# A change to a kernel

A Trainium2 kernel in raw Bass for eight cores. Each change is traced through the code before it is run; then its result is given, and at the end why.

## The inputs

From the reference program:

~~~python
D_MODEL = 1024
BATCH = 4
SEQ = 4096
DEPTH = 2
CHUNK = 64
CONV_WIDTH = 3
D_CONV = 1024
D_GMLP = 1024
GMLP_BLOCK = 128
N_GROUPS_GMLP = 8
D_POOL = 1024
POOL_WINDOWS = (2, 4, 8, 16)
POOL_GROUP = D_POOL // len(POOL_WINDOWS)
N_BRANCHES = 3
D_FF = 2816
D_IN = 3 * D_CONV + 2 * D_GMLP + D_POOL + N_BRANCHES * D_MODEL
ALPHA = (2 * DEPTH) ** 0.25
BETA = (8 * DEPTH) ** -0.25
LN_EPS = 1e-5
kernel_name = "hybrid_conv_gmlp_pool_deepnorm_adaln"
def setup_inputs(seed: int = 0) -> dict:
    key = jax.random.key(seed)
    ks = jax.random.split(key, 26)
    f32 = jnp.float32
    def nrm(k, shape, s):
        return jax.random.normal(k, shape, f32) * s
    L = DEPTH
    w_in_scale = D_MODEL ** -0.5
    return {
        "x": nrm(ks[0], (BATCH, SEQ, D_MODEL), 1.0),
        "c": nrm(ks[1], (BATCH, D_MODEL), 1.0),
        "w_ada": nrm(ks[2], (L, D_MODEL, 6 * D_MODEL), 0.5 * D_MODEL ** -0.5),
        "b_ada": nrm(ks[3], (L, 6 * D_MODEL), 0.02),
        "w_in": nrm(ks[4], (L, D_MODEL, D_IN), w_in_scale),
        "b_in": nrm(ks[5], (L, D_IN), 0.01),
        "conv_a": nrm(ks[6], (L, CONV_WIDTH, D_CONV), 0.5),
        "w_a_out": nrm(ks[7], (L, D_CONV, D_MODEL), D_CONV ** -0.5),
        "ln_v_g": 1.0 + nrm(ks[8], (L, D_GMLP), 0.02),
        "ln_v_b": nrm(ks[9], (L, D_GMLP), 0.02),
        "w_spatial": nrm(ks[10], (L, N_GROUPS_GMLP, GMLP_BLOCK, GMLP_BLOCK), 0.5 * GMLP_BLOCK ** -0.5),
        "b_spatial": 1.0 + nrm(ks[11], (L, N_GROUPS_GMLP, GMLP_BLOCK), 0.02),
        "w_b_out": nrm(ks[12], (L, D_GMLP, D_MODEL), D_GMLP ** -0.5),
        "w_pool": nrm(ks[13], (L, len(POOL_WINDOWS), POOL_GROUP, POOL_GROUP), POOL_GROUP ** -0.5),
        "pool_scale": 1.0 + nrm(ks[14], (L, D_POOL), 0.02),
        "w_o": nrm(ks[15], (L, D_MODEL, D_MODEL), BETA * D_MODEL ** -0.5),
        "ln1_g": 1.0 + nrm(ks[16], (L, D_MODEL), 0.02),
        "ln1_b": nrm(ks[17], (L, D_MODEL), 0.02),
        "w_up": nrm(ks[18], (L, D_MODEL, 2 * D_FF), w_in_scale),
        "b_up": nrm(ks[19], (L, 2 * D_FF), 0.01),
        "conv_ffn": nrm(ks[20], (L, CONV_WIDTH, D_FF), 0.5),
        "conv_ffn_b": nrm(ks[21], (L, D_FF), 0.01),
        "w_down": nrm(ks[22], (L, D_FF, D_MODEL), BETA * D_FF ** -0.5),
        "ln2_g": 1.0 + nrm(ks[23], (L, D_MODEL), 0.02),
        "ln2_b": nrm(ks[24], (L, D_MODEL), 0.02),
    }
~~~

## The kernel

This version passes the check below. Parts that the changes do not touch are left out, as marked.

~~~python
import numpy as np
from contextlib import ExitStack
import concourse.bass as bass
import concourse.mybir as mybir
from concourse.bass_utils import run_bass_kernel_spmd
F32 = mybir.dt.float32
BF16 = mybir.dt.bfloat16
AF = mybir.ActivationFunctionType
ALU = mybir.AluOpType
ESZ = {F32: 4, BF16: 2}
D = 1024
SEQ = 4096
NBATCH = 4
DEPTH = 2
DFF = 2816
NFC = DFF // 128
ALPHA = (2 * DEPTH) ** 0.25
EPS = 1e-5
POOL_W = (2, 4, 8, 16)
TT = 1152
TOK_IN = 2 * TT
TOK_OUT = 2048
LEAD = 16
ROWE = 1168
SEGE = 400
NW = 9
NROW = 5
NSEG = 8
NLN = 6
SLOT = 2048
V_BIN = 0
V_BADA = 72
V_CONVA = 120
V_LN1G = 144
V_LN1B = 152
V_LN2G = 160
V_LN2B = 168
V_BUP = 176
V_CONVF = 220
V_CONVFB = 286
V_LNVG = 308
V_LNVB = 316
NV = 324
# ... lines 44 to 46 left out
    def chunk(mat, cc, nk=8):
        for k in range(nk):
            blocks.append((mat, k, cc))
    def close():
        assert len(blocks) % 16 == 0
        for i in range(0, len(blocks), 16):
            plan.append(("B", blocks[i:i + 16]))
        del blocks[:]
# ... lines 55 to 84 left out
PLAN = slot_plan()
NPLAN = len(PLAN)
WHERE = {}
# ... lines 88 to 99 left out
    run = 1
# ... lines 101 to 112 left out
    if ap.tensor.name == "PS":
# ... lines 114 to 116 left out
    def __init__(self):
        self.tr = {}
# ... lines 119 to 154 left out
class Rec:
    def __init__(self, nc, es):
        self.nc = nc
        self.es = es
        self.engs = ["pe", "act", "dve", "pool", "sp"]
        self.sems = {}
        self.val = {}
        self.waited = {e: {} for e in self.engs}
        self.ops = {e: [] for e in self.engs}
        self.book = Book()
        self.pending = {e: ([], []) for e in self.engs}
        for e in self.engs:
            self.newsem(e)
    def newsem(self, name):
        self.sems[name] = self.es.enter_context(self.nc.semaphore("s_" + name))
        self.val[name] = 0
    def op(self, eng, fn, reads=(), writes=(), sem=None, inc=1, signal=True):
        rd = [spans(a) for a in reads]
        wr = [spans(a) for a in writes]
# ... lines 174 to 178 left out
        for s, v in need.items():
            if s == "pe" and eng == "pe":
                continue
            if self.waited[eng].get(s, 0) >= v:
                continue
            self.waited[eng][s] = v
# ... lines 185 to 200 left out
    def wait_all(self, eng, toks):
        waits = [(s, v) for s, v in toks if self.waited[eng].get(s, 0) < v]
        for s, v in waits:
            self.waited[eng][s] = v
        self.ops[eng].append((waits, None, None, 0))
    def replay(self, e, eng):
        for waits, fn, tok, inc in self.ops[eng]:
            for s, v in waits:
                e.wait_ge(self.sems[s], v)
            if fn is None:
                continue
            ins = fn(e)
            if tok is not None:
                ins.then_inc(self.sems[tok[0]], inc)
class Buf:
    def __init__(self, pool, dt):
        self.pool = pool
        self.dt = dt
        self.slot = None
        self.left = 0
        self.until = 0.0
    def base(self):
        ap = self.pool.aps[self.slot if self.slot is not None else 0]
        return ap if self.dt == F32 else ap.bitcast(self.dt)
    def __getitem__(self, key):
        return Ref(self, lambda b: b[key])
    def view(self, f):
        return Ref(self, f)
class Ref:
    def __init__(self, buf, f):
        self.buf = buf
        self.f = f
    def ap(self):
        return self.f(self.buf.base())
class Pool:
    def __init__(self, name, aps):
        self.name = name
        self.aps = aps
        self.free = [0.0] * len(aps)
        self.queue = []
        self.at = 0
def ap_of(x):
    return x.ap() if isinstance(x, Ref) else x
def where(x):
    name, iv = spans(ap_of(x))
    if isinstance(x, Ref):
        return ("buf", id(x.buf)), iv
    return name, iv
class Node:
    def __init__(self, eng, cost, emit, reads, writes, allocs, loose, dma):
        self.eng = eng
        self.cost = cost
        self.emit = emit
        self.reads = reads
        self.writes = writes
        self.allocs = allocs
        self.loose = loose
        self.dma = dma
        self.wait = 0
        self.nexts = []
        self.ready = 0.0
class Plan:
    def __init__(self):
        self.nodes = []
    def add(self, eng, cost, emit, reads=(), writes=(), allocs=(), loose=False, dma=0.0):
        n = Node(eng, cost, emit, list(reads), list(writes), list(allocs), loose, dma)
        for b in allocs:
            if not loose:
                b.pool.queue.append(b)
        self.nodes.append(n)
        return n
    def order(self):
        nodes = self.nodes
        book = Book()
        for i, n in enumerate(nodes):
            rd = [where(a) for a in n.reads]
            wr = [where(a) for a in n.writes]
            prev = {j for _, j in book.need(rd, wr) if j != i}
            prev |= {k for k, _ in book.need(rd, wr) if k != i}
            n.wait = len(prev)
            for j in prev:
                nodes[j].nexts.append(i)
            book.note(rd, wr, (i, i))
            bufs = {id(a.buf): a.buf for a in n.reads + n.writes if isinstance(a, Ref)}
            n.bufs = list(bufs.values())
            for b in n.bufs:
                b.left += 1
        engs = ["pe", "act", "dve", "pool", "sp"]
        clock = {e: 0.0 for e in engs}
        ready = {e: [] for e in engs}
        strict = [i for i, n in enumerate(nodes) if n.eng == "pe" and not n.loose]
        sat = 0
        line = 0.0
        for i, n in enumerate(nodes):
            if n.wait == 0:
                ready[n.eng].append(i)
        out = []
        while len(out) < len(nodes):
            best = None
            for e in engs:
                mine = None
                head = strict[sat] if sat < len(strict) else -1
                for i in ready[e]:
                    n = nodes[i]
                    if e == "pe" and not n.loose and i != head:
                        continue
                    t = max(n.ready, clock[e])
                    ok = all(b.slot is not None or b in n.allocs for b in n.bufs)
                    for b in n.allocs:
                        p = b.pool
                        if not n.loose and p.queue[p.at] is not b:
                            ok = False
                            break
                        t = max(t, min(p.free))
                    if not ok or t == float("inf"):
                        continue
                    key = (int(t * 8), i)
                    if mine is None or key < mine[0]:
                        mine = (key, t, i)
                if mine is not None and (best is None or mine[1] < best[1]):
                    best = mine
            assert best is not None, "no node can go: %d of %d" % (len(out), len(nodes))
            t, i = best[1], best[2]
            n = nodes[i]
            ready[n.eng].remove(i)
            if n.eng == "pe" and not n.loose:
                sat += 1
            for b in n.allocs:
                p = b.pool
                s = p.free.index(min(p.free))
                b.slot = s
                p.free[s] = float("inf")
                if not n.loose:
                    p.at += 1
            done = t + n.cost
            clock[n.eng] = done
            if n.dma:
                line = max(line, done) + n.dma
                done = line + 2.0
            for b in n.bufs:
                b.left -= 1
                b.until = max(b.until, done)
                if b.left == 0:
                    b.pool.free[b.slot] = b.until + 0.1
            for j in n.nexts:
                m = nodes[j]
                m.wait -= 1
                m.ready = max(m.ready, done + (0.0 if m.eng == n.eng else 0.12))
                if m.wait == 0:
                    ready[m.eng].append(j)
            out.append(n)
        return out
def thirds(lo, hi):
    n = hi - lo
    step = (-(-n // 3) + 1) // 2 * 2
    return [(lo, lo + step), (lo + step, lo + 2 * step), (lo + 2 * step, hi)]
def build_program():
    nc = bass.Bass("TRN2", target_bir_lowering=False)
    es = ExitStack()
    with es:
        def din(name, shape):
            return nc.dram_tensor(name, list(shape), F32, kind="ExternalInput").ap()
        xs = din("xs", [128, 8, TOK_IN])
        crow_d = din("crow", [128, D])
        mask_d = din("mask", [128, 1])
        corr_d = din("corr", [128, 4, 16])
        vecs_d = din("vecs", [128, DEPTH, NV])
        bv_d = din("bv", [DEPTH, 128, D])
        psc_d = din("psc", [DEPTH, 128, D])
        bsb_d = din("bsb", [DEPTH, 128, 8, 128])
        wsT_d = din("wsT", [128, DEPTH * 8 * 128])
        wpool_d = din("wpool", [DEPTH, 2, 128, D])
        wada_d = din("wada", [DEPTH, 48, 128, D])
        wstream = din("wstream", [DEPTH, NPLAN, 128, SLOT])
        y = nc.dram_tensor("y", [128, 8, TOK_OUT], F32, kind="ExternalOutput").ap()
        def sb(name, shape, dt):
            return es.enter_context(nc.sbuf_tensor(name, list(shape), dt))
        xT = sb("xT", [128, 8, TT], F32)
        hT = sb("hT", [128, 8, TT], BF16)
        big = sb("big", [128, 3 * 8 * TT], BF16)
        wsl = sb("wsl", [128, NW, SLOT // 2], F32)
        rows = sb("rows", [128, NROW, ROWE], F32)
        segs = sb("segs", [128, NSEG, SEGE], F32)
        lns = sb("lns", [128, NLN, SEGE], F32)
        vecs = sb("vecs_s", [128, DEPTH, NV], F32)
        ada = sb("ada", [128, DEPTH, 48], F32)
        der = sb("der", [128, DEPTH, 9, 8], F32)
        hb = sb("hb", [128, DEPTH, 24], F32)
        cvb = sb("cvb", [128, DEPTH, NFC], F32)
        mask = sb("mask_s", [128, 1], F32)
        corr = sb("corr_s", [128, 4, 16], F32)
        wsT = sb("wsT_s", [128, DEPTH, 8, 128], BF16)
        wpl = sb("wpl", [128, 8, 256], BF16)
        ones = sb("ones_s", [128, 128], BF16)
        prodcar = sb("prodcar", [128, DEPTH, 8, 2], F32)
        qcar = sb("qcar", [128, DEPTH, 8, LEAD], F32)
        afcar = sb("afcar", [128, DEPTH, NFC, 2], F32)
        stat = sb("stat", [128, 4, 16], F32)
        epsc = sb("epsc", [128, 1], F32)
        mhalf = sb("mhalf", [128, 1], F32)
        PS = es.enter_context(nc.psum_tensor("PS", [128, 8, 512], F32))
        preA = big[:, 0:8 * TT].rearrange("p (c t) -> p c t", c=8)
        preB = big[:, 8 * TT:16 * TT].rearrange("p (c t) -> p c t", c=8)
        tok = big[:, 16 * TT:16 * TT + 9 * D].rearrange("p (b f) -> p b f", b=9)
        mbf = big[:, 16 * TT:24 * TT].rearrange("p (c t) -> p c t", c=8)
        fT = big[:, 0:NFC * TT].rearrange("p (c t) -> p c t", c=NFC)
        p_ps = Pool("ps", [PS[:, i, :] for i in range(8)])
        p_w = Pool("w", [wsl[:, i, :] for i in range(NW)])
        p_row = Pool("row", [rows[:, i, :] for i in range(NROW)])
        p_seg = Pool("seg", [segs[:, i, :] for i in range(NSEG)])
        p_ln = Pool("ln", [lns[:, i, :] for i in range(NLN)])
        R = Rec(nc, es)
        P = Plan()
        for i in range(NW):
            R.newsem("w%d" % i)
        for i in range(NROW):
            R.newsem("r%d" % i)
        for n in ["x%d" % i for i in range(6)] + ["y%d" % i for i in range(3)]:
            R.newsem(n)
        def simple(eng, cost, call, reads, writes, allocs):
            def emit():
                R.op(eng, call, reads=[ap_of(a) for a in reads], writes=[ap_of(a) for a in writes])
            P.add(eng, cost, emit, reads, writes, allocs)
        def size(x):
            n = 1
            for _, c in ap_of(x).ap[1:]:
                n *= c
            return n
        def act(out, in_, func, bias=0.0, scale=1.0, new=()):
            rd = [in_] + [a for a in (bias, scale) if not isinstance(a, float)]
            simple("act", 0.22 + 0.00084 * size(in_),
                   lambda e: e.activation(out=ap_of(out), in_=ap_of(in_), func=func,
                                          bias=ap_of(bias) if not isinstance(bias, float) else bias,
                                          scale=ap_of(scale) if not isinstance(scale, float) else scale),
                   rd, [out], new)
        def vcost(n, rate=1.042):
            return 0.13 + 0.001 * rate * n
        def tt(out, a, b, op, new=(), eng="dve"):
            cost = vcost(size(a)) if eng == "dve" else 0.25 + 0.0022 * size(a)
            simple(eng, cost, lambda e: e.tensor_tensor(out=ap_of(out), in0=ap_of(a), in1=ap_of(b), op=op),
                   [a, b], [out], new)
        def ts(out, a, s1, op0, s2=None, op1=None, new=()):
            rd = [a] + [x for x in (s1, s2) if x is not None and not isinstance(x, float)]
            def call(e):
                v1 = ap_of(s1) if not isinstance(s1, float) else s1
                if op1 is None:
                    return e.tensor_scalar(out=ap_of(out), in0=ap_of(a), scalar1=v1, scalar2=None, op0=op0)
                v2 = ap_of(s2) if not isinstance(s2, float) else s2
                return e.tensor_scalar(out=ap_of(out), in0=ap_of(a), scalar1=v1, scalar2=v2, op0=op0, op1=op1)
            simple("dve", vcost(size(a), 0.8), call, rd, [out], new)
        def stt(out, a, s, b, op0, op1, new=()):
            rd = [a, b] + ([] if isinstance(s, float) else [s])
            simple("dve", vcost(size(a)),
                   lambda e: e.scalar_tensor_tensor(out=ap_of(out), in0=ap_of(a),
                                                    scalar=s if isinstance(s, float) else ap_of(s),
                                                    in1=ap_of(b), op0=op0, op1=op1),
                   rd, [out], new)
        def cp(out, a, new=()):
            simple("dve", vcost(size(a), 0.6), lambda e: e.tensor_copy(out=ap_of(out), in_=ap_of(a)), [a], [out], new)
        def mset(out, v):
            simple("dve", vcost(size(out)), lambda e: e.memset(ap_of(out), v), [], [out], ())
        def pe(mms, new=(), loose=False):
            def emit():
                for i, (o, l, r, st, sp_) in enumerate(mms):
                    oa, la, ra = ap_of(o), ap_of(l), ap_of(r)
                    R.op("pe", lambda e, oa=oa, la=la, ra=ra, st=st, sp_=sp_: e.matmul(oa, la, ra, start=st, stop=sp_),
                         reads=(la, ra), writes=(oa,), signal=i == len(mms) - 1)
            cost = sum(max(0.1, 0.0025 + size(m[2]) / 2400.0) for m in mms)
            outs = {id(m[0]): m[0] for m in mms}
            P.add("pe", cost, emit, [x for m in mms for x in (m[1], m[2])], list(outs.values()), new, loose)
        def dma(eng, out, in_, sem, nbytes, reads=(), writes=(), new=(), cost=None):
            def emit():
                name = sem() if callable(sem) else sem
                R.op(eng, lambda e: e.dma_start(out=ap_of(out), in_=ap_of(in_)),
                     reads=[ap_of(a) for a in reads], writes=[ap_of(a) for a in writes], sem=name, inc=16)
            P.add(eng, cost or (1.0 if eng == "pool" else 0.6), emit, reads, writes, new, dma=nbytes / 290e3)
        def V(l, col, n=1):
            return vecs[:, l, col:col + n]
        loaded = {}
        def slot_of(l, run, i):
            key = (l, run, i)
            if key not in loaded:
                b = Buf(p_w, BF16)
                loaded[key] = b
                dst = b[:, 0:SLOT]
                dma("pool", dst, wstream[l, i], lambda b=b: "w%d" % b.slot, 128 * SLOT * 4, writes=[dst], new=[b])
            return loaded[key]
        def blk(l, run, mat, k, cc):
            i, q = WHERE[(mat, k, cc)]
            return slot_of(l, run, i)[:, q * 128:(q + 1) * 128]
        def row_load(src, dt=F32):
            b = Buf(p_row, dt)
            dst = b[:, 0:D]
            dma("sp", dst, src, lambda b=b: "r%d" % b.slot, 128 * D * 4, writes=[dst], new=[b])
            return b
        def bank():
            return Buf(p_ps, F32)
        def seg(dt=F32):
            return Buf(p_seg, dt)
        def proj(l, run, mat, cc, src, lo, hi, nk=8):
            b = bank()
            o = b[:, 0:hi - lo]
            pe([(o, blk(l, run, mat, k, cc), src[:, k, lo:hi], k == 0, k == nk - 1) for k in range(nk)], new=[b])
            return o
        nconst = [0]
        def const(eng, out, in_, nbytes):
            name = "c%d" % nconst[0]
            nconst[0] += 1
            R.newsem(name)
            dma(eng, out, in_, name, nbytes, writes=[out])
        crow = Buf(p_row, F32)
        dma("sp", crow[:, 0:D], crow_d, lambda: "r%d" % crow.slot, 128 * D * 4, writes=[crow[:, 0:D]], new=[crow])
        const("sp", vecs[:], vecs_d, 128 * DEPTH * NV * 4)
        const("sp", mask[:], mask_d, 512)
        const("sp", corr[:].rearrange("p a b -> p (a b)"), corr_d.rearrange("p a b -> p (a b)"), 128 * 256)
        for l in range(DEPTH):
            const("pool", wsT[:, l].rearrange("p b c -> p (b c)"), wsT_d[:, l * 1024:(l + 1) * 1024], 128 * 4096)
        mset(ones[:], 1.0)
        mset(epsc[:], EPS)
        mset(mhalf[:], -0.5)
        for l in range(DEPTH):
            simple("dve", 0.6, lambda e, l=l: e.memset(wsT[64:128, l, :, 0:64], 0.0), [], [wsT[:, l, :, :]], ())
        act(crow[:, 0:D], crow[:, 0:D], AF.Silu)
        def ada_chunk(l, k):
            w = row_load(wada_d[l, k])
            o = ada[:, l, k:k + 1]
            tt(w[:, 0:D], w[:, 0:D], crow[:, 0:D], ALU.mult)
            simple("act", 1.2, lambda e: e.activation(out=ap_of(w[:, 0:D]), in_=ap_of(w[:, 0:D]), func=AF.Identity,
                                                      bias=0.0, scale=1.0, accum_out=o),
                   [w[:, 0:D]], [w[:, 0:D], o], ())
        def ada_bias(l, k0, n):
            tt(ada[:, l, k0:k0 + n], ada[:, l, k0:k0 + n], V(l, V_BADA + k0, n), ALU.add)
        def der_in1(l):
            ada_bias(l, 0, 16)
            sh1, sc1 = ada[:, l, 0:8], ada[:, l, 8:16]
            if l == 0:
                ts(der[:, l, 0, :], sc1, 1.0, ALU.add)
                cp(der[:, l, 1, :], sh1)
            else:
                stt(der[:, l, 0, :], sc1, 1.0, V(l - 1, V_LN2G, 8), ALU.add, ALU.mult)
                stt(der[:, l, 1, :], sc1, 1.0, V(l - 1, V_LN2B, 8), ALU.add, ALU.mult)
                tt(der[:, l, 1, :], der[:, l, 1, :], sh1, ALU.add)
        def der_gate1(l):
            ada_bias(l, 16, 8)
            ts(der[:, l, 8, :], ada[:, l, 16:24], 0.5, ALU.mult)
        def der_in2(l):
            ada_bias(l, 24, 16)
            sh2, sc2 = ada[:, l, 24:32], ada[:, l, 32:40]
            stt(der[:, l, 2, :], sc2, 1.0, V(l, V_LN1G, 8), ALU.add, ALU.mult)
            stt(der[:, l, 3, :], sc2, 1.0, V(l, V_LN1B, 8), ALU.add, ALU.mult)
            tt(der[:, l, 3, :], der[:, l, 3, :], sh2, ALU.add)
        def der_res(l):
            ts(der[:, l, 4, :], V(l, V_LN1G, 8), ALPHA, ALU.mult)
            ts(der[:, l, 5, :], V(l, V_LN1B, 8), ALPHA, ALU.mult)
            ts(der[:, l, 6, :], V(l, V_LN2G, 8), ALPHA, ALU.mult)
            ts(der[:, l, 7, :], V(l, V_LN2B, 8), ALPHA, ALU.mult)
            ts(hb[:, l, :], V(l, V_BIN + 48, 24), 0.5, ALU.mult)
            tt(cvb[:, l, :], V(l, V_CONVF + 2 * NFC, NFC), V(l, V_BUP, NFC), ALU.mult)
        todo = []
        def tick(n=1):
            for _ in range(n):
                if todo:
                    todo.pop(0)()
        def drain(mark=None):
            while todo and (mark is None or mark in todo):
                todo.pop(0)()
        class Norm:
            def __init__(self, lo, hi):
                self.lo, self.hi = lo, hi
                self.rs = self.rq = None
            def feed(self, j):
                lo, hi = self.lo, self.hi
                n = hi - lo
                r = xT[:, j, lo:hi]
                if j == 0:
                    return
                if j == 1:
                    self.rs, self.rq = Buf(p_ln, F32), Buf(p_ln, F32)
                    act(self.rq[:, 0:n], xT[:, 0, lo:hi], AF.Square, new=[self.rq])
                    tt(self.rs[:, 0:n], xT[:, 0, lo:hi], r, ALU.add, new=[self.rs])
                else:
                    out = hT[:, 0, lo:hi] if j == 7 else self.rs[:, 0:n]
                    tt(out, self.rs[:, 0:n], r, ALU.add)
                sq = seg()
                act(sq[:, 0:n], r, AF.Square, new=[sq])
                out = hT[:, 1, lo:hi] if j == 7 else self.rq[:, 0:n]
                tt(out, self.rq[:, 0:n], sq[:, 0:n], ALU.add)
            def finish(self, sc, sh):
                lo, hi = self.lo, self.hi
                n = hi - lo
                b1, b2 = bank(), bank()
                s1, s2 = b1[:, 0:n], b2[:, 0:n]
                pe([(s1, ones[:], hT[:, 0, lo:hi], True, True), (s2, ones[:], hT[:, 1, lo:hi], True, True)],
                   new=[b1, b2], loose=True)
                mean, rstd = self.rs[:, 0:n], self.rq[:, 0:n]
                ts(mean, s1, 1.0 / D, ALU.mult)
                tt(rstd, mean, mean, ALU.mult)
                stt(rstd, s2, 1.0 / D, rstd, ALU.mult, ALU.subtract)
                def emit():
                    a = ap_of(rstd)
                    R.op("act", lambda e: e.activation(out=a, in_=a, func=AF.Ln, bias=epsc[:, 0:1], scale=1.0),
                         reads=(a, epsc[:, 0:1]), writes=(a,))
                    R.op("act", lambda e: e.activation(out=a, in_=a, func=AF.Exp, bias=0.0, scale=-0.5),
                         reads=(a,), writes=(a,))
                P.add("act", 4.0, emit, [rstd, epsc[:, 0:1]], [rstd])
                for c in range(8):
                    r = xT[:, c, lo:hi]
                    tt(r, r, mean, ALU.subtract)
                    tt(r, r, rstd, ALU.mult)
                    if sc is not None:
                        act(hT[:, c, lo:hi], r, AF.Identity, bias=sh(c), scale=sc(c))
        def residual(c, lo, hi, sc, sh):
            act(xT[:, c, lo:hi], xT[:, c, lo:hi], AF.Identity, bias=sh, scale=sc)
        def mixing(l, run, c0, first):
            parts = thirds(c0, TT)
            at = lambda col: LEAD + col - c0
            mhi = 256
            prods = {}
            def mixA(c, s):
                lo, hi = parts[s]
                e0 = lo - 2 if first and s == 0 else lo
                n = hi - e0
                if s == 0:
                    prods[c] = Buf(p_row, F32)
                row = prods[c]
                new = [row] if s == 0 else []
                if s == 0 and not first:
                    cp(row[:, LEAD - 2:LEAD], prodcar[:, l, c, :], new=new)
                    new = []
                pzx = proj(l, run, "w_in", 16 + c, hT, e0, hi)
                pzc = proj(l, run, "w_in", 8 + c, hT, e0, hi)
                pzb = proj(l, run, "w_in", c, hT, lo, hi)
                zx = seg()
                act(zx[:, 0:n], pzx, AF.Identity, bias=V(l, V_BIN + 16 + c), new=[zx])
                stt(row[:, at(e0):at(hi)], pzc, V(l, V_BIN + 8 + c), zx[:, 0:n], ALU.add, ALU.mult, new=new)
                if first and e0 < mhi:
                    w = row[:, at(e0):at(min(mhi, hi))]
# ... lines 638 to 674 left out
            A = lambda c, s: (lambda: mixA(c, s))
            W = lambda b: (lambda: mixV(b))
# ... lines 677 to 734 left out
            for jp in range(4):
# ... lines 736 to 810 left out
                for c in (2 * jp, 2 * jp + 1):
                    for lo, hi in parts:
                        if l == 0:
                            residual(c, lo, hi, ALPHA, 0.0)
                        else:
                            residual(c, lo, hi, der[:, l - 1, 6, c:c + 1], der[:, l - 1, 7, c:c + 1])
            for s, (lo, hi) in enumerate(parts):
                nrm = Norm(lo, hi)
                for j in range(8):
                    po = proj(l, run, "w_o", j, mbf, lo, hi)
                    r = xT[:, j, lo:hi]
                    stt(r, po, der[:, l, 8, j:j + 1], r, ALU.mult, ALU.add)
                    nrm.feed(j)
                nrm.finish(lambda c: der[:, l, 2, c:c + 1], lambda c: der[:, l, 3, c:c + 1])
        def ffn(l, run, c0, first, last_out):
            parts = thirds(c0 - 2, TT) if first else thirds(c0, TT)
            if first:
                parts[0] = (c0, parts[0][1])
            at = lambda col: LEAD + col - c0
            rowsF = {}
            def upA(c, s):
                lo, hi = parts[s]
                e0 = lo - 2 if first and s == 0 else lo
                if s == 0:
                    rowsF[c] = Buf(p_row, F32)
                row = rowsF[c]
                new = [row] if s == 0 else []
                if s == 0 and not first:
                    cp(row[:, LEAD - 2:LEAD], afcar[:, l, c, :], new=new)
                    new = []
                pa = proj(l, run, "w_up", c, hT, e0, hi)
                act(row[:, at(e0):at(hi)], pa, AF.Identity, bias=V(l, V_BUP + c), new=new)
                if first and e0 < 256:
                    w = row[:, at(e0):at(min(256, hi))]
                    ts(w, w, mask[:, 0:1], ALU.mult)
                n = hi - lo
                cv = seg()
                act(cv[:, 0:n], row[:, at(lo):at(hi)], AF.Identity, bias=0.0, scale=V(l, V_CONVF + 2 * NFC + c), new=[cv])
                stt(cv[:, 0:n], row[:, at(lo) - 1:at(hi) - 1], V(l, V_CONVF + NFC + c), cv[:, 0:n], ALU.mult, ALU.add)
                stt(cv[:, 0:n], row[:, at(lo) - 2:at(hi) - 2], V(l, V_CONVF + c), cv[:, 0:n], ALU.mult, ALU.add)
                act(cv[:, 0:n], cv[:, 0:n], AF.Gelu_apprx_tanh, bias=V(l, V_CONVFB + c))
                if s == 2 and first:
                    cp(afcar[:, l, c, :], row[:, at(TT) - 2:at(TT)])
                return cv
            def upG(c, s, cv):
                lo, hi = parts[s]
                pg = proj(l, run, "w_up", NFC + c, hT, lo, hi)
                stt(fT[:, c, lo:hi], pg, V(l, V_BUP + NFC + c), cv[:, 0:hi - lo], ALU.add, ALU.mult)
            NB = 4
            order = [(c, s) for s in range(3) for c in range(NB)] + [(c, s) for c in range(NB, NFC) for s in range(3)]
            SK = 2
            held = []
            for i, (c, s) in enumerate(order):
# ... lines 864 to 866 left out
                if i % 3 == 2:
                    tick()
                if i >= 16 and (i - 16) % 6 == 0:
                    cc = (i - 16) // 6
                    if cc < 8:
                        for lo, hi in parts:
                            residual(cc, lo, hi, der[:, l, 4, cc:cc + 1], der[:, l, 5, cc:cc + 1])
            while held:
                upG(*held.pop(0))
            drain()
            def down(j, s, nrm):
                lo, hi = parts[s]
                po = proj(l, run, "w_down", j, fT, lo, hi, NFC)
                r = xT[:, j, lo:hi]
                stt(r, po, ada[:, l, 40 + j:41 + j], r, ALU.mult, ALU.add)
                nrm.feed(j)
            norms = [Norm(lo, hi) for lo, hi in parts]
            for j in range(4):
                for s in range(3):
                    down(j, s, norms[s])
            for s, (lo, hi) in enumerate(parts):
                for j in range(4, 8):
                    down(j, s, norms[s])
                if not last_out:
                    norms[s].finish(lambda c: der[:, l + 1, 0, c:c + 1], lambda c: der[:, l + 1, 1, c:c + 1])
                else:
                    norms[s].finish(None, None)
                    for c in range(8):
                        residual(c, lo, hi, V(l, V_LN2G + c), V(l, V_LN2B + c))
                    o0 = lo - 256 if run == 0 else lo + TT - 256
                    src = xT[:, :, lo:hi]
                    dma("sp", y[:, :, o0:o0 + hi - lo], src, "y%d" % s, 1024 * (hi - lo) * 4, reads=[src])
        def load_x(run):
            for s in range(3):
                lo, hi = s * 384, (s + 1) * 384
                dst = xT[:, :, lo:hi]
                dma("sp", dst, xs[:, :, run * TT + lo:run * TT + hi], "x%d" % (run * 3 + s), 1024 * 384 * 4, writes=[dst])
        def make_h0():
            for s in range(3):
                lo, hi = s * 384, (s + 1) * 384
                for c in range(8):
                    act(hT[:, c, lo:hi], xT[:, c, lo:hi], AF.Identity, bias=der[:, 0, 1, c:c + 1], scale=der[:, 0, 0, c:c + 1])
        for k in range(16):
            ada_chunk(0, k)
        load_x(0)
        der_in1(0)
        make_h0()
        for l in range(DEPTH):
            der_res(l)
        for k in range(16, 24):
            todo.append(lambda k=k: ada_chunk(0, k))
        todo.append(lambda: der_gate1(0))
        for k in range(24, 40):
            todo.append(lambda k=k: ada_chunk(0, k))
        todo.append(lambda: der_in2(0))
        for k in range(40, 48):
            todo.append(lambda k=k: ada_chunk(0, k))
        todo.append(lambda: ada_bias(0, 40, 8))
        for k in range(48):
            todo.append(lambda k=k: ada_chunk(1, k))
        todo.append(lambda: der_in1(1))
        todo.append(lambda: der_gate1(1))
        todo.append(lambda: der_in2(1))
        todo.append(lambda: ada_bias(1, 40, 8))
        mixing(0, 0, 126, True)
        ffn(0, 0, 128, True, False)
        mixing(1, 0, 254, True)
        ffn(1, 0, 256, True, True)
        load_x(1)
        make_h0()
        mixing(0, 1, 0, False)
        ffn(0, 1, 0, False, False)
        mixing(1, 1, 0, False)
        ffn(1, 1, 0, False, True)
        for n in P.order():
            n.emit()
        R.wait_all("sp", [("y%d" % s, R.val["y%d" % s]) for s in range(3)])
        with nc.Block() as block:
            @block.tensor
            def _(e):
                R.replay(e, "pe")
            @block.scalar
            def _(e):
                R.replay(e, "act")
            @block.vector
            def _(e):
                R.replay(e, "dve")
            @block.gpsimd
            def _(e):
                R.replay(e, "pool")
            @block.sync
            def _(e):
                R.replay(e, "sp")
    return nc
def _fm(v, nch):
    return np.ascontiguousarray(np.asarray(v, np.float32).reshape(nch, 128).T)
_CACHE = {}
def kernel(x, c, w_ada, b_ada, w_in, b_in, conv_a, w_a_out, ln_v_g, ln_v_b,
# ... lines 965 to 973 left out
    bsb = np.zeros((DEPTH, 128, 8, 128), np.float32)
    wsT = np.zeros((128, DEPTH, 8, 128), np.float32)
    wpool = np.zeros((DEPTH, 2, 128, D), np.float32)
    wada = np.zeros((DEPTH, 48, 128, D), np.float32)
    wstream = np.zeros((DEPTH, NPLAN, 128, SLOT), np.float32)
    for l in range(DEPTH):
        vecs[:, l, V_BIN:V_BIN + 72] = _fm(b_in[l], 72)
        vecs[:, l, V_BADA:V_BADA + 48] = _fm(b_ada[l], 48)
        vecs[:, l, V_CONVA:V_CONVA + 24] = np.concatenate([_fm(conv_a[l][k], 8) for k in range(3)], axis=1)
        vecs[:, l, V_LN1G:V_LN1G + 8] = _fm(ln1_g[l], 8)
        vecs[:, l, V_LN1B:V_LN1B + 8] = _fm(ln1_b[l], 8)
        vecs[:, l, V_LN2G:V_LN2G + 8] = _fm(ln2_g[l], 8)
        vecs[:, l, V_LN2B:V_LN2B + 8] = _fm(ln2_b[l], 8)
        vecs[:, l, V_BUP:V_BUP + 44] = _fm(b_up[l], 44)
        vecs[:, l, V_CONVF:V_CONVF + 66] = np.concatenate([_fm(conv_ffn[l][k], NFC) for k in range(3)], axis=1)
# ... lines 989 to 993 left out
        bsb[l] = np.asarray(b_spatial[l], np.float32)[None, :, :]
        wsT[:, l] = np.transpose(np.asarray(w_spatial[l], np.float32), (2, 0, 1))
        wp = np.asarray(w_pool[l], np.float32).reshape(8, 128, 256).transpose(1, 0, 2).reshape(128, 2, D)
        wpool[l] = wp.transpose(1, 0, 2)
        wada[l] = np.asarray(w_ada[l], np.float32).T.reshape(48, 128, D)
        for i, s in enumerate(PLAN):
            if s[0] == "B":
                for q, (mat, k, cc) in enumerate(s[1]):
                    wstream[l, i, :, q * 128:(q + 1) * 128] = mats[mat][l][k * 128:(k + 1) * 128, cc * 128:(cc + 1) * 128]
            else:
                _, hf, kh = s
                w = mats["w_in"][l][kh * 512:(kh + 1) * 512, 4096 + hf * 512:4096 + (hf + 1) * 512]
                wstream[l, i] = w.reshape(4, 128, 512).transpose(1, 0, 2).reshape(128, SLOT)
    wsT = np.ascontiguousarray(wsT.reshape(128, DEPTH * 8 * 128))
    shared = {"vecs": vecs, "bv": bv, "psc": psc, "bsb": bsb, "wsT": wsT, "wpool": wpool, "wada": wada, "wstream": wstream}
    in_maps = []
    for core in range(8):
# ... lines 1011 to 1017 left out
        m["xs"] = np.ascontiguousarray(xs.T.reshape(8, 128, TOK_IN).transpose(1, 0, 2))
        m["crow"] = np.ascontiguousarray(np.broadcast_to(c[b][None, :], (128, D)))
        m["mask"] = np.full((128, 1), float(half), np.float32)
        cr = np.ones((4, 16), np.float32)
        if half == 0:
            for i, w in enumerate(POOL_W):
                for t in range(16):
                    cr[i, t] = w / min(t + 1, w)
        m["corr"] = np.ascontiguousarray(np.broadcast_to(cr[None], (128, 4, 16)))
        in_maps.append(m)
# ... lines 1028 to 1031 left out
    for core in range(8):
# ... lines 1033 to 1036 left out
~~~

## The check

Each version is built for the chip and then run in the instruction-level simulator with its race detector on. The run must end, and the outputs must be finite and agree with the reference within bounds. A version can fail by a data race, a semaphore race, a deadlock, NaN or inf, wrong values, a read of memory that it has not written, or a refusal by the build. The simulator fills memory that was never written with NaN and refuses most reads of bytes that still belong to an earlier tile.

## Change 1, to the kernel above

~~~diff
--- before.py
+++ after.py
@@ -306,12 +306,15 @@
                         continue
                     t = max(n.ready, clock[e])
                     ok = all(b.slot is not None or b in n.allocs for b in n.bufs)
+                    asks = {}
                     for b in n.allocs:
                         p = b.pool
-                        if not n.loose and p.queue[p.at] is not b:
+                        k = asks.get(id(p), 0)
+                        asks[id(p)] = k + 1
+                        if not n.loose and p.queue[p.at + k] is not b:
                             ok = False
                             break
-                        t = max(t, min(p.free))
+                        t = max(t, sorted(p.free)[k])
                     if not ok or t == float("inf"):
                         continue
                     key = (int(t * 8), i)
@@ -396,6 +399,7 @@
         qcar = sb("qcar", [128, DEPTH, 8, LEAD], F32)
         afcar = sb("afcar", [128, DEPTH, NFC, 2], F32)
         stat = sb("stat", [128, 4, 16], F32)
+        crow = sb("crow_s", [128, D], F32)
         epsc = sb("epsc", [128, 1], F32)
         mhalf = sb("mhalf", [128, 1], F32)
         PS = es.enter_context(nc.psum_tensor("PS", [128, 8, 512], F32))
@@ -483,7 +487,11 @@
                 b = Buf(p_w, BF16)
                 loaded[key] = b
                 dst = b[:, 0:SLOT]
-                dma("pool", dst, wstream[l, i], lambda b=b: "w%d" % b.slot, 128 * SLOT * 4, writes=[dst], new=[b])
+                after = []
+                if l == 0 and run == 0 and i >= 2:
+                    s = 0 if i < 5 else 2
+                    after = [xT[:, 0, s * 384:(s + 1) * 384]]
+                dma("pool", dst, wstream[l, i], lambda b=b: "w%d" % b.slot, 128 * SLOT * 4, reads=after, writes=[dst], new=[b])
             return loaded[key]
         def blk(l, run, mat, k, cc):
             i, q = WHERE[(mat, k, cc)]
@@ -508,38 +516,55 @@
             nconst[0] += 1
             R.newsem(name)
             dma(eng, out, in_, name, nbytes, writes=[out])
-        crow = Buf(p_row, F32)
-        dma("sp", crow[:, 0:D], crow_d, lambda: "r%d" % crow.slot, 128 * D * 4, writes=[crow[:, 0:D]], new=[crow])
+        const("sp", crow[:], crow_d, 128 * D * 4)
         const("sp", vecs[:], vecs_d, 128 * DEPTH * NV * 4)
-        const("sp", mask[:], mask_d, 512)
-        const("sp", corr[:].rearrange("p a b -> p (a b)"), corr_d.rearrange("p a b -> p (a b)"), 128 * 256)
-        for l in range(DEPTH):
-            const("pool", wsT[:, l].rearrange("p b c -> p (b c)"), wsT_d[:, l * 1024:(l + 1) * 1024], 128 * 4096)
         mset(ones[:], 1.0)
         mset(epsc[:], EPS)
         mset(mhalf[:], -0.5)
-        for l in range(DEPTH):
-            simple("dve", 0.6, lambda e, l=l: e.memset(wsT[64:128, l, :, 0:64], 0.0), [], [wsT[:, l, :, :]], ())
-        act(crow[:, 0:D], crow[:, 0:D], AF.Silu)
+        def load_wsT():
+            for l in range(DEPTH):
+                const("pool", wsT[:, l].rearrange("p b c -> p (b c)"), wsT_d[:, l * 1024:(l + 1) * 1024], 128 * 4096)
+            for l in range(DEPTH):
+                simple("dve", 0.6, lambda e, l=l: e.memset(wsT[64:128, l, :, 0:64], 0.0), [], [wsT[:, l, :, :]], ())
+        act(crow[:], crow[:], AF.Silu)
+        def ada_dot(l, k, w):
+            o = ada[:, l, k:k + 1]
+            tt(w, w, crow[:], ALU.mult)
+            simple("act", 1.25, lambda e: e.activation(out=ap_of(w), in_=ap_of(w), func=AF.Identity,
+                                                       bias=0.0, scale=1.0, accum_out=o),
+                   [w], [w, o], ())
         def ada_chunk(l, k):
-            w = row_load(wada_d[l, k])
-            o = ada[:, l, k:k + 1]
-            tt(w[:, 0:D], w[:, 0:D], crow[:, 0:D], ALU.mult)
-            simple("act", 1.2, lambda e: e.activation(out=ap_of(w[:, 0:D]), in_=ap_of(w[:, 0:D]), func=AF.Identity,
-                                                      bias=0.0, scale=1.0, accum_out=o),
-                   [w[:, 0:D]], [w[:, 0:D], o], ())
+            ada_dot(l, k, row_load(wada_d[l, k])[:, 0:D])
+        def ada_first():
+            got = {}
+            for i in range(16):
+                k = i // 2 + (8 if i % 2 == 0 else 0)
+                if i < 13:
+                    w = big[:, i * 2 * D:(i + 1) * 2 * D].bitcast(F32)
+                    const("sp", w, wada_d[0, k], 128 * D * 4)
+                else:
+                    w = row_load(wada_d[0, k])[:, 0:D]
+                got[k] = w
+            return got
+        def h0_first(got):
+            for c in range(8):
+                ada_dot(0, 8 + c, got[8 + c])
+                ada_dot(0, c, got[c])
+                stt(der[:, 0, 0, c:c + 1], ada[:, 0, 8 + c:9 + c], 1.0, V(0, V_BADA + 8 + c), ALU.add, ALU.add)
+                tt(der[:, 0, 1, c:c + 1], ada[:, 0, c:c + 1], V(0, V_BADA + c), ALU.add)
+                act(hT[:, c, 0:384], xT[:, c, 0:384], AF.Identity, bias=der[:, 0, 1, c:c + 1], scale=der[:, 0, 0, c:c + 1])
+            for s in range(1, 3):
+                for c in range(8):
+                    act(hT[:, c, s * 384:(s + 1) * 384], xT[:, c, s * 384:(s + 1) * 384], AF.Identity,
+                        bias=der[:, 0, 1, c:c + 1], scale=der[:, 0, 0, c:c + 1])
         def ada_bias(l, k0, n):
             tt(ada[:, l, k0:k0 + n], ada[:, l, k0:k0 + n], V(l, V_BADA + k0, n), ALU.add)
         def der_in1(l):
             ada_bias(l, 0, 16)
             sh1, sc1 = ada[:, l, 0:8], ada[:, l, 8:16]
-            if l == 0:
-                ts(der[:, l, 0, :], sc1, 1.0, ALU.add)
-                cp(der[:, l, 1, :], sh1)
-            else:
-                stt(der[:, l, 0, :], sc1, 1.0, V(l - 1, V_LN2G, 8), ALU.add, ALU.mult)
-                stt(der[:, l, 1, :], sc1, 1.0, V(l - 1, V_LN2B, 8), ALU.add, ALU.mult)
-                tt(der[:, l, 1, :], der[:, l, 1, :], sh1, ALU.add)
+            stt(der[:, l, 0, :], sc1, 1.0, V(l - 1, V_LN2G, 8), ALU.add, ALU.mult)
+            stt(der[:, l, 1, :], sc1, 1.0, V(l - 1, V_LN2B, 8), ALU.add, ALU.mult)
+            tt(der[:, l, 1, :], der[:, l, 1, :], sh1, ALU.add)
         def der_gate1(l):
             ada_bias(l, 16, 8)
             ts(der[:, l, 8, :], ada[:, l, 16:24], 0.5, ALU.mult)
@@ -906,30 +931,30 @@
                 lo, hi = s * 384, (s + 1) * 384
                 for c in range(8):
                     act(hT[:, c, lo:hi], xT[:, c, lo:hi], AF.Identity, bias=der[:, 0, 1, c:c + 1], scale=der[:, 0, 0, c:c + 1])
-        for k in range(16):
-            ada_chunk(0, k)
+        first_ada = ada_first()
         load_x(0)
-        der_in1(0)
-        make_h0()
+        const("sp", mask[:], mask_d, 512)
+        const("sp", corr[:].rearrange("p a b -> p (a b)"), corr_d.rearrange("p a b -> p (a b)"), 128 * 256)
+        h0_first(first_ada)
         for l in range(DEPTH):
             der_res(l)
-        for k in range(16, 24):
-            todo.append(lambda k=k: ada_chunk(0, k))
-        todo.append(lambda: der_gate1(0))
-        for k in range(24, 40):
-            todo.append(lambda k=k: ada_chunk(0, k))
-        todo.append(lambda: der_in2(0))
-        for k in range(40, 48):
-            todo.append(lambda k=k: ada_chunk(0, k))
-        todo.append(lambda: ada_bias(0, 40, 8))
-        for k in range(48):
-            todo.append(lambda k=k: ada_chunk(1, k))
-        todo.append(lambda: der_in1(1))
-        todo.append(lambda: der_gate1(1))
-        todo.append(lambda: der_in2(1))
-        todo.append(lambda: ada_bias(1, 40, 8))
+        load_wsT()
+        idle = lambda: None
+        def spread(items, rest):
+            for f in items:
+                todo.append(f)
+                todo.extend([idle] * rest)
+        C = lambda l, k: (lambda: ada_chunk(l, k))
+        spread([C(0, k) for k in range(16, 24)] + [lambda: der_gate1(0)] + [C(0, k) for k in range(24, 40)] + [lambda: der_in2(0)], 0)
+        spread([C(0, k) for k in range(40, 48)] + [lambda: ada_bias(0, 40, 8)], 1)
+        late = [C(1, k) for k in range(16)] + [lambda: der_in1(1)]
+        last = [C(1, k) for k in range(16, 24)] + [lambda: der_gate1(1)] + [C(1, k) for k in range(24, 40)] + [lambda: der_in2(1)]
+        last += [C(1, k) for k in range(40, 48)] + [lambda: ada_bias(1, 40, 8)]
         mixing(0, 0, 126, True)
+        drain()
+        spread(late, 0)
         ffn(0, 0, 128, True, False)
+        spread(last, 0)
         mixing(1, 0, 254, True)
         ffn(1, 0, 256, True, True)
         load_x(1)
~~~

### Trace

1. The hunks, in order.
- `order`: per-pool counter `asks`, `p.queue[p.at + k]`, `sorted(p.free)[k]`; touches slot choice in all pools.
- New SBUF tensor `crow_s`, [128, 1024] fp32.
- `slot_of`: `reads=after`, a declared read of `xT[:, 0, 0:384]` or `xT[:, 0, 768:1152]` on weight DMAs with l = 0, run = 0, i ≥ 2.
- Prologue: `crow` loaded by `const`; `mask`, `corr`, `wsT` loads moved; new `ada_dot`, `ada_first` (13 fp32 views of `big`, 3 row buffers, 13 new semaphores), `h0_first`; `der_in1` loses its l == 0 branch.
- Main sequence: `todo` refilled in three stages, with a `drain()` after the first `mixing`.

2. Scheduler hunk. For one alloc, k = 0 and `sorted(p.free)[0]` equals `min(p.free)`. The two-bank node in `finish` (`new=[b1, b2], loose=True`) now waits for the second-smallest free time. The assignment loop takes `min` twice and marks the first `inf`, so both banks are free. This is stricter than before. Can it stall the plan? Banks are released by their DVE and ACT readers, which do not depend on the loose node.

3. SBUF total, since `crow_s` adds 4096 bytes per partition: xT 36864, hT 18432, big 55296, wsl 36864, rows 23360, segs 12800, lns 9600, vecs 2592, ada 384, der 576, hb 192, cvb 176, mask 4, corr 256, wsT 4096, wpl 4096, ones 256, prodcar 128, qcar 1024, afcar 352, stat 256, epsc 4, mhalf 4. These add to 207612, and to 211708 with `crow_s`. The Trainium skill, "SBUF — State Buffer", gives 224 KiB active less 16 KiB of descriptor scratch: about 208 KiB. The margin is about 1,100 bytes over 24 tensors, which holds unless alignment padding averages above about 45 bytes each. Semaphores: 5 + 9 + 5 + 9 = 28, plus 2 + 13 + 2 + 2 = 19 constants, 47 in all against the 256 on the core, of which some are reserved.

4. `ada_first` by hand. i = 0: k = 8, `big[0:2048]`. i = 1: k = 0, `big[2048:4096]`. i = 6: k = 11. i = 12: k = 14, `big[24576:26624]`, inside the 27648 elements of `big`. i = 13, 14, 15 give k = 6, 15, 7 through `row_load`. The even i cover 8..15 and the odd i cover 0..7, so every `got[k]` exists. Each view is 2048 bf16 = 1024 fp32 and starts at a multiple of 4096 bytes into `big`. The bytes before `big` are multiples of 4. Source and destination are both fp32, so the SP queue does no cast. The row pool has 5 slots, `crow` no longer holds one, and three loads fit at once.

5. Are the views of `big` ordered against later bf16 writes to `preA`, `preB` and `tok`? `tt(w, w, crow[:])` and the accumulate ACT list `w` as read and write, and the tensor name stays `big`. The `ESZ` table points to byte intervals, and `Buf.base` already mixes dtypes on one slot. `spans`, `need` and `note` are partly left out. Dataflow closes part of it independently. Every `proj` sums over `src[:, k, lo:hi]` for k = 0..7, so it reads `hT[:, 7, ...]`. That write comes from an ACT instruction depending on chunks 15 and 7 only, but the eight chunks `hT[:, c]` together depend on all sixteen dots. So any write to `big` that follows a projection from `hT` comes after every accumulate instruction.

6. `h0_first` values. Before the change: `der0 = (ada + b) + 1` and `der1 = ada + b`. Now `stt(..., ada[8+c], 1.0, V(0, V_BADA + 8 + c), add, add)` gives (ada + 1) + b, and `tt` gives ada[c] + b[c]. These agree up to rounding. `ada[:, 0, 0:16]` stays without bias; its only printed reader was `der_in1`, now called as `der_in1(1)` alone, so `V(l - 1, ...)` is layer 0. All operands are [128, 1] SBUF slices from partition 0. `load_x(0)` is recorded before `h0_first`, so `xT` has a writer. Run 1's `make_h0` reads the same `der[:, 0, 0:2]`, never rewritten. ACT alternates accumulate and Identity instructions; `o` is a declared write, so the DVE reader waits on it.

7. `reads=after`. The DMA itself still reads only `wstream`. The declared read makes the pool queue wait for `x0` or `x2` to reach 16, and makes later writers of `xT[:, 0, range]` wait on that slot's semaphore. Can this form a cycle? In program order a slot is requested at its first use. The `w_o` slots come after `residual(0, ...)`, so they wait for it, and it needs only earlier slots. `stt(r, po, ...)` for j = 0 waits on already requested slots. FFN slots requested after `finish` wait for the normalisation of chunk 0, which needs no later slot.
- In `down`, j = 0 has its 22 blocks requested first, then writes `xT[:, 0]`. Later slots wait for the write with s = 2, overlapping 768:1152. The PE order is (0,0), (0,1), (0,2), (1,0), so those matmuls precede the waiting ones. Every edge points forward, and slots are taken in `queue` order.
- The tail of the second slot also holds blocks for j = 1, but it is already loaded.

8. Is a wait on `w%d` ambiguous? A slot is refilled only after the matmul readers of its previous content finish, so each slot semaphore has one DMA in flight. A late waiter asks for an older multiple of 16, already passed by that DMA. The Trainium skill, "DMA: Bandwidth & Descriptors", warns of two in-flight DMAs sharing a count. The new waiters are ACT, DVE and, in `load_x(1)`, SP, waiting on monotone values. Each `const` owns a fresh semaphore.

9. Moved constants. `mask` and `corr` are recorded before `mixing`. `load_wsT()` records the two loads, then the memsets with a declared write of `wsT[:, l]`, also before `mixing`. `act(crow[:], crow[:], AF.Silu)` follows its load and precedes every `ada_dot`. The removed block carried no explicit waits.

10. `todo` timing. The first list keeps the old order: 8 chunks, `der_gate1(0)`, 16 chunks, `der_in2(0)`, with no idles. So ticks in `mixing` reach these at the counts they did before. The ticks inside `mixing` are partly left out. By the `drain()` after it at the latest, `ada_bias(0, 40, 8)` is recorded, before `down` reads `ada[:, 0, 40 + j]`. `late` (17 items) finishes by the `drain()` in `ffn`, before `finish` reads `der[:, 1, 0:2]`.

11. The riskiest point is `last`. `der_gate1(1)` is item 9 and `der_in2(1)` is item 26, and `mixing(1, 0, ...)` reads `der[:, 1, 8]` and `der[:, 1, 2:4]` in its closing loop. `mixing` is one function for both layers. In the passing version layer 0 needed items 9 and 26 recorded before that same loop, with only `mixing`'s own ticks to pop them. The queue is empty before `spread(last, 0)`, so the positions match exactly. This holds unless the tick count depends on `l`, which the printed lines do not show. `ada_bias(1, 40, 8)` is covered by the `drain()` in `ffn(1, ...)`, ahead of `down`.

12. Weighing. No fault is certain on any schedule. The possible ones, in the order they would be met: SBUF padding beyond about 1,100 bytes at build, a stall of the planner from the added `xT` edges, and an unwritten `der[:, 1]` read. The riskiest new access is the read of `der[:, 1, 2:4]` in `mixing(1, 0, ...)`, closed by `spread(last, 0)` placing `der_in2(1)` at position 26, as for layer 0. The version is expected to pass.

Verdict before the run: it passes the check (chance of passing: 77 in 100).

### Result

The version passed the check.

## Why change 1 passed

A near version failed with a data race:

~~~text
PsumBankConflict: PSUM bank conflict (core 0): DVE READ(PS) and the earlier Activation READ(PS) both use PSUM bank 0, partitions 0-31, and nothing orders them: the earlier instruction is Activation instruction #1523 and engine DVE is only synchronized with Activation instructions through #1519.
Prior Instruction I-21681 : ACT Activation out=[dt.float32@rows_set+784:[[5840, 128], [1, 384]]] in=[dt.float32@PS_set:[[4096, 128], [1, 384]], dt.float32@vecs_s_set+176:[[648, 128], [1, 1]], 1, 0] func=ActivationFunctionType.Identity  update:S[s_act]++1
[cut]
~~~

From that version to this one:

~~~diff
--- before.py
+++ after.py
@@ -307,10 +307,13 @@
                     t = max(n.ready, clock[e])
                     ok = all(b.slot is not None or b in n.allocs for b in n.bufs)
+                    asks = {}
                     for b in n.allocs:
                         p = b.pool
-                        if not n.loose and p.queue[p.at] is not b:
+                        k = asks.get(id(p), 0)
+                        asks[id(p)] = k + 1
+                        if not n.loose and p.queue[p.at + k] is not b:
                             ok = False
                             break
-                        t = max(t, min(p.free))
+                        t = max(t, sorted(p.free)[k])
                     if not ok or t == float("inf"):
                         continue
~~~

The place most likely to break is bank choice for the two-bank node in `finish`: `pe([...], new=[b1, b2], loose=True)`. The rule comes from the code. With `t = max(t, min(p.free))`, both banks are tested against the same smallest entry, so one free bank lets the node go. The assignment then sets `p.free[s] = float("inf")`. If the other seven banks are live, the second `p.free.index(min(p.free))` is taken over eight `inf` values and returns slot 0. `b2` then shares bank 0 with a live buffer.

The message fits: bank 0, an ACT read of a 384-column `PS` operand with bias `vecs_s_set+176` (`V_BUP`, so `pa` in `upA`), and an unordered DVE read. Which read that is cannot be seen; the message is cut there. The Trainium skill, "PSUM — Partial Sum Buffer", agrees: two engines on one bank and quadrant collide, reads against reads included.

`t = max(t, sorted(p.free)[k])` closes it. For `b2`, k = 1; with one bank free that entry is `inf`, and `t == float("inf")` holds the node back.

The original kernel has the old line too. No printed line protects it; its plan likely never placed that node with a single bank free. The chip: not run.

The trace in hindsight. Step 2 decided it: it saw that `sorted(p.free)[k]` leaves both banks free, but called this only "stricter" and missed that the old line could hand out a live bank. Step 12 ranked the `der[:, 1, 2:4]` read above it.

Step 5 is too wide in "any write to `big` that follows a projection from `hT` comes after every accumulate instruction". It holds for the 16 dots of `h0_first`, which include all that use `big`; the other 80 of 96 run later, on row buffers. Its "Every `proj` sums over `src[:, k, lo:hi]` for k = 0..7", and so reads `hT`, is false: `down` passes `fT` with `NFC` blocks, and the `w_o` calls pass `mbf`.

The byte sum (211708) and semaphore count (47) recount correctly. Steps 5, 7, 8, 10 and 11 rested on left-out lines (`spans`, `need`, `slot_plan`, the ticks in `mixing`). The pass settles, for the build and simulator, SBUF space, the planner stall and the `der[:, 1]` timing.

To carry over. When a change reorders work under a hand-written slot planner, check that a node taking two buffers from one pool waits for two free slots. Run the slot choice by hand with exactly one slot free and see which slot the second buffer gets.
